# A change to a kernel

A Trainium2 kernel in Tile. Each change is traced through the code before it is run; then its result is given, and at the end why.

## The inputs

From the reference program:

~~~python
D_MODEL = 1024
BATCH = 1
SEQ = 1024
DEPTH = 1
N_MIXERS = 2
EPS = 1e-6
GDN_QK_HEADS = 8
GDN_V_HEADS = 16
GDN_HEAD_DIM = 128
GDN_CONV = 4
GDN_CHUNK = 64
GDN_QK_W = GDN_QK_HEADS * GDN_HEAD_DIM
GDN_V_W = GDN_V_HEADS * GDN_HEAD_DIM
GDN_CONV_W = 2 * GDN_QK_W + GDN_V_W
GDN_IN = GDN_CONV_W + GDN_V_W + 2 * GDN_V_HEADS
NSA_HEADS = 16
NSA_GROUPS = 4
NSA_HPG = NSA_HEADS // NSA_GROUPS
NSA_HEAD_DIM = 64
NSA_CMP_LEN = 32
NSA_CMP_STRIDE = 16
NSA_SLC_LEN = 64
NSA_TOP_K = 8
NSA_WINDOW = 512
NSA_QBLOCK = 128
NSA_Q_W = NSA_HEADS * NSA_HEAD_DIM
NSA_KV_W = NSA_GROUPS * NSA_HEAD_DIM
NSA_IN = 2 * NSA_Q_W + 6 * NSA_KV_W + 3 * NSA_HEADS
REL_BUCKETS = 32
REL_MAX_DIST = 128
NEG_INF = -1e30
N_HEADS_A = 4
HEAD_DIM_A = 64
W_A = N_HEADS_A * 2 * HEAD_DIM_A
N_HEADS_B = 4
HEAD_DIM_B = D_MODEL // 8
W_B = N_HEADS_B * HEAD_DIM_B
CONV_W = 4
Q_BLOCK = 128
MLSTM_CHUNK = 64
N_IN = 4 * W_A + 5 * W_B + 2 * N_HEADS_B + 2 * D_MODEL
_drawn_inputs = setup_inputs
def setup_inputs(seed=0):
    out = dict(first_inputs(seed))
    for name, value in second_inputs(seed + 1).items():
        if name != "x":
            out[name + "_2"] = value
    return out
def setup_inputs(seed=0):
    import zlib
    import numpy as np
    out = dict(_drawn_inputs(seed))
    spreads = {}
    factors = {'ada_b': 3.06}
    for name, (base, spread) in spreads.items():
        noise = np.random.default_rng([zlib.crc32(name.encode()), seed]).standard_normal(out[name].shape)
        drawn = base * np.exp(spread * noise) if base else spread * noise
        out[name] = jnp.asarray(drawn.astype(out[name].dtype))
    for name, factor in factors.items():
        out[name] = (out[name] * factor).astype(out[name].dtype)
    return out
~~~

## The kernel

This version passes the check below. Parts that the changes do not touch are left out, as marked.

~~~python
from collections import deque
from contextlib import ExitStack
import concourse.bass as bass
import concourse.tile as tile
from concourse import mybir
F32 = mybir.dt.float32
F32R = mybir.dt.float32r
AF = mybir.ActivationFunctionType
OP = mybir.AluOpType
PSUM = bass.MemoryType.PSUM
DRAM = bass.MemoryType.DRAM
T = 1024
D = 1024
EPS = 1e-6
HQ = 8
HV = 16
KD = D // 128
NCH = T // 128
def ap_of(a, offset, dims):
    return bass.AP(tensor=a.tensor, offset=a.offset + offset, ap=dims)
class Job:
    def __init__(self):
        self.done = self.ready = False
        self.out = None
class Pace:
    ENGINES = ("tensor", "vector", "scalar", "gpsimd", "sync")
    def __init__(self):
        self.t = dict.fromkeys(self.ENGINES, 0.0)
        self.dma = 0.0
        self.slots, self.seen, self.count = {}, {}, {}
        self.table = None
    def box(self, ap):
        t = ap.tensor
        if getattr(t, "cap_key", None) is None:
            return None
        if t.name not in self.seen:
# ... lines 37 to 69 stand in the diff
            n *= c
# ... lines 71 to 77 stand in the diff
        if eng == "scalar":
            f = args.get("func", None)
            load = 0.0
            if f is not None and f not in (AF.Copy, AF.Square):
# ... lines 82 to 92 stand in the diff
        if kw.get("accum_out") is not None:
            outs.append(kw["accum_out"])
# ... lines 95 to 101 stand in the diff
        if op == "dma_start":
            n = 4
            for _, c in outs[0].ap:
                n *= c
            self.t[eng] = start + 0.05
            self.dma = max(self.dma, start) + n / 190e3
            end = self.dma + 2.0
# ... lines 109 to 116 stand in the diff
        self.net, self.name, self.eng = net, name, eng
    def __getattr__(self, op):
# ... lines 119 to 128 stand in the diff
                PROBE[r.ins.name] = (self.name, op, *x, plan[-1])
# ... lines 130 to 135 stand in the diff
        for e in Pace.ENGINES:
            setattr(self, e, Engine(net, e, getattr(nc, e)))
# ... lines 138 to 162 stand in the diff
        self.cp = pool(name="consts", bufs=1)
        self.hp = pool(name="acts", bufs=16)
        self.wp = pool(name="weights", bufs=3)
        self.dp = pool(name="scratch", bufs=1, space=DRAM)
        self.pp = pool(name="pproj", bufs=2, space=PSUM)
        self.gp = pool(name="psmall", bufs=2, space=PSUM)
# ... lines 169 to 176 stand in the diff
    def ps(self, name="g"):
        return self.gp.tile([128, 512], F32, name=name, tag="g")
    def pss(self, name):
# ... lines 180 to 197 stand in the diff
            try:
                next(self.cur.gen)
# ... lines 200 to 222 stand in the diff
        if not job.ready:
            self.hot.flush()
    def wspec(self, w, row0, col0, m, n, stride):
        spec = dict(w=w, row0=row0, col0=col0, m=m, n=n, stride=stride, idx=len(self.wseq))
        self.wseq.append(spec)
# ... lines 228 to 232 left out
            raw = self.wp.tile([128, 512], F32, name="wraw", tag="wraw")
# ... lines 234 to 258 left out
    def mm3(self, out, wt, mv, start, stop):
        nc = self.nc
# ... lines 261 to 267 stand in the diff
        def gen():
            a = acts()
            ps = self.pp.tile([128, 1024], F32, name="proj", tag="pp")
            k = 0
            for s in specs:
                wt = self.wget(s)
                for kk in range(s["n"]):
                    if kk == 1:
                        self.wnext(s)
                    for h in halves:
                        self.mm3(ps[:m, h * 512:h * 512 + 512], wt[kk], a[k][h], k == 0, k == nk - 1)
                        if not (k == nk - 1 and h == halves[-1]):
                            yield
# ... lines 281 to 286 stand in the diff
        return job
    def by_halves(self, *jobs):
        for j in jobs:
            for _ in range(8):
                next(j.gen)
                yield
        for j in jobs:
# ... lines 294 to 335 left out
    def p(self, name, k=None):
        n, m = self.col[name]
        return self.par[:, n:n + m] if k is None else self.par[:, n + k:n + k + 1]
    def modulated(self):
        nc, i = self.nc, self.i
        cond = self.const([128, KD], "cond")
        nc.scalar.activation(cond, self.p("c"), AF.Silu)
        self.mod = self.const([128, 24], "mod")
# ... lines 344 to 350 stand in the diff
            nc.scalar.activation(junk, x, AF.Square, accum_out=rstat[:, t:t + 1])
        tiles = []
        for cols in range(2):
            for part in range(2):
                for kk in range(0, KD, 2):
                    n = len(tiles) % 8
                    w = self.sp.tile([128, 2, 512], F32, name="adaw", tag="v" if n < 4 else "qT" if n < 6 else "kT",
# ... lines 358 to 368 left out
        self.hid = []
        def ada(cols):
            p, pr = self.pss("ada"), self.pss("adar")
            t = self.sp.tile([128, 2048], F32, name="adacc", tag="U", bufs=1)
            acc, row = t[:, :512], t[:, 512:1024]
# ... lines 374 to 406 left out
        for _ in ada(0):
# ... lines 408 to 414 left out
        for _ in ada1:
# ... lines 416 to 420 left out
        def load(ct, k0):
# ... lines 422 to 424 left out
        def product(ct, k0):
            if k0 == 0:
                sums[ct] = self.sp.tile([128, 128], F32, name="adga", tag="adga", bufs=4)
            for k in range(4):
                c = cond[:, k0 + k:k0 + k + 1]
                if k0 + k:
                    nc.vector.scalar_tensor_tensor(sums[ct], w[0][:, k], c, sums[ct], op0=OP.mult, op1=OP.add)
                else:
                    nc.vector.tensor_scalar(sums[ct], w[0][:, k], c, None, op0=OP.mult)
        def add(c0):
            p = self.ps()
            for q in range(4):
                nc.tensor.matmul(p[:, q:q + 1], sums[c0 + q], self.ones[:, 0:1], start=True, stop=True)
            m = slice(16 + c0, 20 + c0)
            nc.vector.tensor_tensor(self.mod[:, m], p[:, :4], self.p("ada_b")[:, m], OP.add)
        def item(f, *a):
# ... lines 441 to 449 stand in the diff
        if shift is None:
            nc.vector.tensor_scalar(v, p, scale, None, op0=OP.mult)
        else:
            nc.vector.tensor_scalar(v, p, scale, shift, op0=OP.mult, op1=OP.add)
        nc.scalar.copy(hi, v)
        self.split_lo(lo, v, hi)
    def gates(self, job):
        nc, i = self.nc, self.i
        ba = job.out
# ... lines 459 to 481 left out
        self.gc = a3("gc")
# ... lines 483 to 517 left out
    def delta_consts(self):
        nc = self.nc
        self.V = self.sp.tile([128, 16, 128], F32, name="Vinv", bufs=1)
# ... lines 521 to 525 left out
    def conv_items(self, dst, ps, wcol):
        nc = self.nc
        def tap(t, a, b):
            d = 3 - t
            a = max(a, d)
            return lambda: nc.vector.scalar_tensor_tensor(dst[:, a:b], ps[:, a - d:b - d], wcol(t), dst[:, a:b],
                                                          op0=OP.mult, op1=OP.add)
# ... lines 533 to 569 stand in the diff
        E = S["E"]
        yield from self.drain(self.cold)
        yield from self.wait(job)
        self.wlo_eng = nc.vector
        for e in E:
            nc.scalar.activation(e, e, AF.Exp)
        kT = S["kT"] = job.out
# ... lines 577 to 579 left out
        U = sp.tile([128, 2, 8, 128], F32, name="U", tag="U", bufs=1)
        def evac(q, p):
# ... lines 582 to 609 left out
    def k_norm(self, j):
        S = self.G[j]
        S["knrm"] = self.sp.tile([128, 8], F32, name="knrm", tag="st_kn")
        self.nc.scalar.activation(S["knrm"], S["ssk"], AF.Sqrt, bias=self.eps)
    def prep_v(self, j, jobs):
        nc, sp, S = self.nc, self.sp, self.G[j]
        v = S["v"] = [sp.tile([128, 4, 256], F32, name="v", tag="v", bufs=4) for _ in range(2)]
        for a in range(2):
            yield from self.wait(jobs[a])
            def evac(q, p):
                nc.vector.tensor_tensor(v[q][:, :, a * 128:(a + 1) * 128], p.rearrange("p (n d) -> p n d", d=128),
                                        S["knrm"][:, 4 * q:4 * q + 4][:, :, None].to_broadcast([128, 4, 128]), OP.mult)
            yield from self.token_major(jobs[a].out, evac, 1)
    def prep_q(self, j, job):
        nc, sp, S = self.nc, self.sp, self.G[j]
        yield from self.wait(job, 10)
        qT = S["qT"] = job.out
        ssq = S["ssq"] = sp.tile([128, 8], F32, name="ssq", tag="st_ssq")
        junk = sp.tile([128, 128], F32, name="junk", tag="junk", bufs=4)
        def evac(q, p):
# ... lines 630 to 637 left out
                nc.tensor.matmul(p[:, n * 128:(n + 1) * 128], S["kT"][:, ch], qT[:, ch], start=True, stop=True)
# ... lines 639 to 642 left out
    def blocks(self, S):
        nc, sp = self.nc, self.sp
        U = S["U"]
        Ul = sp.tile([64, 32, 32], F32, name="Ul", tag="Ul", bufs=1)
# ... lines 647 to 656 left out
        def row(r):
            m = 31 - r
            t = tmp[:, :(r + 1) * m].rearrange("p (s c) -> p s c", c=m)
            def f():
                self.wlo_eng = None
# ... lines 662 to 669 stand in the diff
            nc.sync.dma_start(vtd, Ul)
        self.cold.extend([(outp, 1.2)])
        S["blk"] = vd, vtd
    def levels_in(self, j):
        nc, S = self.nc, self.G[j]
        yield from self.drain(self.cold)
# ... lines 676 to 682 left out
    def levels(self, j):
        nc, sp, S = self.nc, self.sp, self.G[j]
        V, VT, U = self.V, self.VT, S["U"]
# ... lines 686 to 726 left out
    def scan(self, j, fill):
        nc, sp, S = self.nc, self.sp, self.G[j]
# ... lines 729 to 742 left out
                nc.tensor.matmul(pk[:, :256], S["kT"][:, ch], st, start=True, stop=True)
                nc.tensor.matmul(pk[:, 256:], S["qT"][:, ch], st, start=True, stop=True)
# ... lines 745 to 782 left out
                nc.tensor.matmul(po[:, sl[a]], S["E"][a][:, n], w[:, sl[a]], start=True, stop=True)
# ... lines 784 to 789 left out
    def finish(self, j, zjobs):
        nc, sp, S = self.nc, self.sp, self.G[j]
# ... lines 792 to 808 left out
        for a in range(2):
            z = zjobs[a].out
            for q in range(2):
# ... lines 812 to 816 left out
                if j == HQ - 1 and q == 0:
# ... lines 818 to 823 stand in the diff
        del self.G[j]
# ... lines 825 to 888 stand in the diff
                else:
                    self.o_load(8, 4, "U", 1)
                yield from self.prep_q(j + 1, Q[j + 1])
    def bcast(self, src, width, name, pool, **kw):
        t = pool.tile([128, width], F32, name=name, **kw)
        self.nc.sync.dma_start(t, ap_of(src, 0, [[0, 128], [1, width]]))
# ... lines 895 to 901 left out
    def o_load(self, h0, n, tag, bufs):
        t = self.sp.tile([128, n, 512], F32, name="oraw", tag=tag, bufs=bufs)
        for k in range(n):
            self.nc.sync.dma_start(t[:, k], self.odram[h0 + k][:, :512])
            self.oraw[0, h0 + k] = t[:, k]
# ... lines 907 to 914 stand in the diff
            self.nc.sync.dma_start(t, self.odram[h][:, r * 512:(r + 1) * 512])
            self.oraw[r, h] = t
    def osplit(self, r, h):
        if h < HV and (r, h) not in self.osp:
            self.oload(r, h)
            t = self.act_slot("ohl")
            self.nc.scalar.copy(t[:, :512], self.oraw[r, h])
            self.split_lo(t[:, 512:], self.oraw[r, h], t[:, :512])
            self.osp[r, h] = (t[:, :512], t[:, 512:])
    def out_jobs(self):
# ... lines 925 to 929 left out
        def psum(r, g):
            t = [self.pp.tile([128, 1024], F32, name="yps", tag="pp") for _ in range(2)]
            ps[r, g] = [t[c // 2][:, (c % 2) * 512:(c % 2) * 512 + 512] for c in range(4)]
        def evac(r, ct, p):
            y = self.yT[r, ct] = self.sp.tile([128, 512], F32, name="yT", tag="yT", bufs=8)
            self.nc.scalar.activation(y, p, AF.Copy, scale=self.mod[:, 16 + ct:17 + ct])
        def rounds(r, g, hs, ahead):
            for h in hs:
                hi, lo = self.wget(spec[r, g, h])[0]
                for c in range(4):
# ... lines 940 to 945 left out
                    if h == HV - 1 and c % 2:
                        for e in (c - 1, c):
                            evac(r, 4 * g + e, ps[r, g][e])
# ... lines 949 to 955 stand in the diff
        def split1(h):
# ... lines 957 to 960 left out
        def split_h2(h):
            if 1 <= h <= KD:
                self.h2split(h - 1, 0)
        def gen_a():
            psum(0, 0)
            for h in range(3):
                self.osplit(0, h)
            yield from rounds(0, 0, range(HV - 2), split0)
        def gen_b():
            yield from rounds(0, 0, range(HV - 2, HV), lambda h: None)
            psum(0, 1)
# ... lines 972 to 978 left out
        self.out_a, self.out_b, self.out_c = Job(), Job(), Job()
        self.out_a.gen, self.out_b.gen, self.out_c.gen = gen_a(), gen_b(), gen_c()
# ... lines 981 to 985 left out
        self.h2[k][r] = (t[:, :512], t[:, 512:])
    def out_phase(self):
        sp = self.sp
        self.fg = self.bcast(self.i["final_g"], 1024, "fg", sp, bufs=1)
        self.xdram = [self.dp.tile([128, 1024], F32, name=f"xdram{t}") for t in range(NCH)]
        self.h2 = [[None, None] for _ in range(KD)]
# ... lines 992 to 998 left out
    def norm_tokens(self, r):
        nc, sp = self.nc, self.sp
        x = []
        for q in range(4):
            x.append(sp.tile([128, 1024], F32, name="x1", tag="x1", bufs=4))
            nc.sync.dma_start(x[q], self.i["x"][0, (4 * r + q) * 128:(4 * r + q + 1) * 128, :])
# ... lines 1005 to 1011 stand in the diff
                p = self.ps()
# ... lines 1013 to 1016 left out
                nc.vector.tensor_tensor(xg, xg, p, OP.add)
# ... lines 1018 to 1033 left out
        for q in range(4):
            nc.vector.tensor_scalar(x[q], x[q], r1[:, q:q + 1], None, op0=OP.mult)
            h.append(sp.tile([128, 1024], F32, name="h2", tag="h2", bufs=4))
# ... lines 1037 to 1042 left out
        for k in range(KD):
# ... lines 1044 to 1047 left out
            nc.vector.tensor_scalar(v, p, self.p("norm_pre", k), None, op0=OP.mult)
            self.hv[k, r] = v
            if r:
                self.h2split(k, 1)
            yield 1
    def pin(self, col0, evac, m=128, halves=(0, 1)):
        return self.product(self.i["w_in_2"], col0, m, 6664, lambda: self.h2, evac, halves)
    def t4(self, name, tag, bufs=2):
        return self.sp.tile([128, 1024], F32, name=name, tag=tag, bufs=bufs)
    def token_major(self, xT, evac, fill):
        for q in range(2):
            p = self.ps()
            for n in range(4):
                self.nc.tensor.transpose(p[:, n * 128:(n + 1) * 128],
                                         xT[:, (4 * q + n) * 128:(4 * q + n + 1) * 128], self.ident)
            evac(q, p)
            yield fill
    def block2_jobs(self):
        nc, i = self.nc, self.i
        def plain(col0, tag, bufs, kind, m=128):
            def evac(ps, job):
                job.out = self.t4(tag, tag, bufs)
                dst, src = job.out[:m], ps[:m]
                if kind == "dve":
                    return [(lambda: nc.vector.tensor_copy(dst, src), 1.2)]
                return [(lambda: nc.scalar.activation(dst, src, kind), 0.5)]
            return self.pin(col0, evac, m)
        def first(col0, half, kind, store):
            def evac(ps, job):
                if half == 0:
                    store[col0] = self.mp.tile([128, 1024], F32, name="first", tag="M")
                job.out = store[col0]
                s = slice(512 * half, 512 * half + 512)
                return [(lambda: nc.scalar.activation(job.out[:, s], ps[:, s], kind), 0.5)]
            return self.pin(col0, evac, halves=(half,))
        def convd(col0, tag, c):
            def evac(ps, job):
                job.out = self.t4(tag, tag)
                return self.conv_items(job.out, ps, lambda t: self.p("conv_qk", t * 8 + c))
            return self.pin(col0, evac)
# ... lines 1088 to 1090 left out
        self.igfg = plain(4608, "prob", 4, AF.Copy, 8)
        self.pre.append([first(c, 1, k, store) for c, k in kinds])
        self.ajobs = [self.pre[1]]
        for h in range(1, 4):
            o = h * 128
            self.ajobs.append([plain(o, "qT", 2, AF.Copy), plain(512 + o, "kT", 2, "dve"),
                               plain(1024 + o, "xT", 2, AF.Copy), plain(1536 + o, "zT", 2, AF.Silu)])
        self.mjobs = []
        for h in range(4):
            o = h * 128
            self.mjobs.append([convd(2560 + o, "kT", 4 + h), plain(3072 + o, "xT", 2, AF.Copy),
                               convd(2048 + o, "qT", h), plain(3584 + o, "xT", 2, AF.Sigmoid),
                               plain(4096 + o, "zT", 2, AF.Silu)])
        self.merged, self.gates2 = {}, {}
        self.cjobs = []
        def gate(ct, br):
            def evac(ps, job):
                g = (self.t4("gate", "gate", 3) if ct or br else
                     self.gp0.tile([128, 1024], F32, name="gate0", tag="gate0"))
                self.gates2[ct, br] = g
                r = [(lambda: nc.scalar.activation(g, ps, AF.Sigmoid), 0.6)]
                if (ct, br) == (7, 1):
# ... lines 1113 to 1116 left out
        def branch(ct, br):
            def evac(ps, job):
# ... lines 1119 to 1123 left out
                eng = nc.vector if ct == 7 else nc.gpsimd
# ... lines 1125 to 1128 left out
        for ct in range(8):
# ... lines 1130 to 1165 left out
    def attention(self, h):
        nc, sp = self.nc, self.sp
        jobs = self.ajobs[h]
        for j in jobs[:3]:
            yield from self.wait(j)
        qT, kT, vT = (j.out for j in jobs[:3])
        if h:
            nc.vector.tensor_scalar(self.bias, self.bias, 0.25, None, op0=OP.mult)
        v = sp.tile([128, 8, 128], F32, name="vtok", tag="vt")
        yield from self.token_major(vT, lambda q, p: nc.scalar.copy(
            v[:, 4 * q:4 * q + 4].rearrange("p n d -> p (n d)"), p), 1)
        y = sp.tile([128, 8, 128], F32, name="y", tag="y", bufs=1)
        ssy = sp.tile([128, 8], F32, name="ssy", tag="ssy")
        sums = sp.tile([128, 2, 8], F32, name="sums", tag="sums")
        junk = sp.tile([128, 128], F32, name="junk", tag="junk", bufs=4)
        prob, pTs = {}, {}
        def scores(i, c):
            S = 128 * (i + 1)
            d = slice(64 * c, 64 * c + 64)
            t = prob[i, c] = self.t4("prob", "prob", 4)[:, :S]
# ... lines 1186 to 1202 left out
        def transposes(i):
            pT = pTs[i] = sp.tile([128, 8, 128], F32, name="pT", tag="pT")
            for q in range(0, i + 1, 4):
# ... lines 1206 to 1210 left out
                dst = pT[:, q:q + m].rearrange("p n c -> p (n c)")
# ... lines 1212 to 1246 left out
        yield from self.wait(jobs[3])
        yield from self.head_out(self.ya, y, ro, self.na[:, h:h + 1], jobs[3].out)
    def head_out(self, store, y, ro, w, zT):
        nc = self.nc
        for q, eng in ((0, nc.vector), (1, nc.gpsimd)):
# ... lines 1252 to 1255 left out
        def evac(q, p):
# ... lines 1257 to 1260 left out
    def mlstm_gates(self):
        nc, sp, i = self.nc, self.sp, self.i
        tl = lambda shape, name, tag=None, bufs=1: sp.tile(shape, F32, name=name, tag=tag or name, bufs=bufs)
        yield from self.wait(self.igfg)
        g = self.igfg.out[:8]
        bi = tl([4, 1], "b_i")
# ... lines 1267 to 1332 left out
    def mlstm(self, h):
        nc, sp = self.nc, self.sp
        jobs = self.mjobs[h]
# ... lines 1336 to 1345 left out
        yield from self.wait(jobs[0])
        kT = jobs[0].out
        yield from self.token_major(kT, lambda q, p: nc.vector.tensor_copy(flat(kt, q), p), 1)
        yield from self.wait(jobs[1])
        yield from self.token_major(jobs[1].out, lambda q, p: nc.scalar.copy(
            v1[:, 4 * q:4 * q + 4, :128], p.rearrange("p (n d) -> p n d", d=128)), 1)
        yield from self.wait(jobs[2])
        qT = jobs[2].out
        yield from self.wait(jobs[3])
        yield from self.token_major(jobs[3].out, lambda q, p: nc.scalar.copy(flat(ot, q), p), 1)
        y = sp.tile([128, 8, 128], F32, name="y", tag="y", bufs=1)
        ssy = sp.tile([128, 8], F32, name="ssy", tag="ssy")
        junk = sp.tile([128, 128], F32, name="junk", tag="junk", bufs=4)
        st, P = {}, {}
        def ahead(n):
            ch = slice(n * 128, (n + 1) * 128)
            p = self.pss("kq")
            nc.tensor.matmul(p[:, :128], kT[:, ch], qT[:, ch], start=True, stop=True)
# ... lines 1364 to 1376 left out
        def out(n):
# ... lines 1378 to 1380 left out
            nm = sp.tile([128, 129], F32, name="nm", tag="nm")
# ... lines 1382 to 1396 left out
        for n in range(NCH):
            if n + 1 < NCH:
# ... lines 1399 to 1403 left out
        yield 4
# ... lines 1405 to 1411 stand in the diff
        self.queue.extend(self.ajobs[1])
        yield from self.mlstm_gates()
        for h in range(4):
            if h:
                self.queue.extend(self.ajobs[h + 1] if h < 3 else self.mjobs[0])
# ... lines 1417 to 1423 left out
    def merge(self):
        nc, sp = self.nc, self.sp
        self.yacts = []
        self.queue.extend(self.cjobs[1:])
        for y in self.ya + self.yb:
            hi, lo = (sp.tile([128, 1024], F32R, name=x, tag="ysp", bufs=16) for x in ("yhi", "ylo"))
            nc.scalar.copy(hi, y)
            for c, eng in ((0, nc.vector), (1, nc.gpsimd)):
                s = slice(512 * c, 512 * c + 512)
                self.split_lo(lo[:, s], y[:, s], hi[:, s], eng)
# ... lines 1434 to 1439 stand in the diff
        def split(k):
# ... lines 1441 to 1453 left out
        def load(t):
            X[t] = self.mp.tile([128, 1024], F32, name="xr", tag="M")
            nc.sync.dma_start(X[t], self.xdram[t])
        def step(t, k, c, p):
            s = slice(t * 128, (t + 1) * 128)
            self.mm3(p, (self.macts[k][0][:, s], self.macts[k][1][:, s]), wo[k, c], k == 0, k == KD - 1)
# ... lines 1460 to 1509 left out
    def run(self):
        with self.tc.manual_schedule():
            with self.work("delta") as self.sp:
                self.pump(self.block1())
            self.mp = self.ctx.enter_context(self.tc.tile_pool(name="mid", bufs=8, reuse_waits="tile"))
            with self.work("outp") as self.sp:
                self.pump(self.out_phase())
            self.gp0 = self.ctx.enter_context(self.tc.tile_pool(name="gate0", bufs=1, reuse_waits="tile"))
            with self.work("heads") as self.sp:
                self.pump(self.heads())
            with self.work("merge") as self.sp:
                self.pump(self.merge())
            with self.work("final") as self.sp:
                self.final()
# ... lines 1524 to 1529 left out
def kernel(**inputs):
# ... lines 1531 to 1534 left out
    arrays, ins = {}, {}
    for name in _INS:
        a = np.ascontiguousarray(inputs[name])
        arrays[f"in_{name}"] = a
        ins[name] = nc.dram_tensor(f"in_{name}", a.shape, mybir.dt.from_np(a.dtype), kind="ExternalInput").ap()
# ... lines 1540 to 1544 left out
~~~

## The check

Each version is built for the chip and then run in the instruction-level simulator with its race detector on. The run must end, and the outputs must be finite and agree with the reference within bounds. A version can fail by a data race, a semaphore race, a deadlock, NaN or inf, wrong values, a read of memory that it has not written, or a refusal by the build. The simulator fills memory that was never written with NaN and refuses most reads of bytes that still belong to an earlier tile. Tile gives a tile its slot at its first write; tiles of one tag take their slots in the order in which the code first writes them, while other ready work may be reordered; a deadlock over slots is found when the kernel is built. The race detector takes semaphore waits and drains, with what follows from them, as order. Queue order serves between TensorE's matmuls and transposes, except in the row-tile case below; on another engine it does not order a compute instruction's write after an earlier compute instruction's read, whatever the distance. It also counts as data races, when nothing orders them, two engines on one PSUM bank and 32-partition quadrant, reads included; two matmuls from different row tiles of one tiling mode into one bank and quadrant; and two Pool instructions in which different Q7 cores both read or both write the same 16 partitions, the cores being counted from each operand's start partition. A wait on an engine's compute instruction covers its earlier compute instructions. Most reads of SBUF or PSUM bytes last written under another tensor's name are refused, padding included.

## Change 1, to the kernel above

~~~diff
--- before.py
+++ after.py
@@ -37,33 +37,43 @@
             k = str(t.cap_key)
             n = self.count[k] = self.count.get(k, -1) + 1
             slot = k, n % (t.bufs or t.tag_meta.bufs)
-            free = max((max(a[4:]) for a in self.slots.get(slot, ())), default=0.0)
-            self.slots[slot] = self.seen[t.name] = [[0, 1 << 30, 0, 1 << 30, 0.0, free]]
+            free = max((max(a[4:6]) for a in self.slots.get(slot, ())), default=0.0)
+            self.slots[slot] = self.seen[t.name] = [[0, 1 << 30, 0, 1 << 30, 0.0, free, None]]
         span = lambda dims: 1 + sum((c - 1) * s for s, c in dims)
+        if bass.MemoryType.PSUM in str(ap.space):
+            return self.seen[t.name], 0, 1, 0, 1
         if bass.MemoryType.DRAM in str(ap.space):
             return self.seen[t.name], 0, 1, ap.offset, ap.offset + span(ap.ap)
         (stride, rows), cols = ap.ap[0], ap.ap[1:]
         p, f = divmod(ap.offset, stride)
         return self.seen[t.name], p, p + rows, f, f + span(cols)
-    def ready(self, boxes, write):
+    def ready(self, eng, boxes, write):
         r = 0.0
         for tile_, p0, p1, f0, f1 in boxes:
             for a in tile_:
                 if a[0] < p1 and p0 < a[1] and a[2] < f1 and f0 < a[3]:
-                    r = max(r, a[4], a[5] if write else 0.0)
+                    t = max(a[4], a[5]) if write else a[4]
+                    if a[6] != eng:
+                        r = max(r, t + self.latency(a[6], eng))
+                    elif eng != "tensor":
+                        r = max(r, a[4] + SELF.get(eng, 0.0))
         return r
-    def note(self, boxes, t, write):
+    def there(self, ap):
+        return self.ready(None, [self.box(ap)], False)
+    def latency(self, src, dst):
+        return 0.27 if dst == "tensor" else 0.2 if src == "tensor" else 0.14
+    def note(self, eng, boxes, t, write):
         for tile_, p0, p1, f0, f1 in boxes:
             if write:
                 tile_[:] = [a for a in tile_ if not (p0 <= a[0] and a[1] <= p1 and f0 <= a[2] and a[3] <= f1)]
-                tile_.append([p0, p1, f0, f1, t, 0.0])
+                tile_.append([p0, p1, f0, f1, t, 0.0, eng])
                 continue
             for a in tile_:
-                if a[:4] == [p0, p1, f0, f1]:
+                if a[:4] == [p0, p1, f0, f1] and a[6] == eng:
                     a[5] = max(a[5], t)
                     break
             else:
-                tile_.append([p0, p1, f0, f1, 0.0, t])
+                tile_.append([p0, p1, f0, f1, 0.0, t, eng])
     def cost(self, eng, op, outs, ins, args):
         n = 1
         for _, c in outs[0].ap[1:]:
@@ -71,7 +81,7 @@
         k = n / 1000
         if eng == "tensor":
             if op == "transpose":
-                return 0.84 * k
+                return 0.85 * k
             return (0.42 if ins[0].dtype == F32R else 1.68) * k
         if eng == "vector":
             return 0.07 + 1.04 * k + (0.06 if op == "scalar_tensor_tensor" else 0)
@@ -82,11 +92,11 @@
                 g = AF.Exp if f == AF.Exp else f
                 load = 0.0 if g == self.table else 1.28
                 self.table = g
-            return load + 0.08 + 0.84 * k + (0.09 if len(outs) > 1 else 0)
+            return load + (0.15 if len(ins) > 1 else 0.08) + 0.83 * k + (0.09 if len(outs) > 1 else 0)
         if op == "memset":
             return 0.05 + 0.83 * k
         return 0.6 + 1.7 * k if op == "tensor_scalar" else 0.15 + 2.1 * k
-    def plan(self, args, kw):
+    def plan(self, eng, args, kw):
         aps = [a for a in (*args, *kw.values()) if isinstance(a, bass.AP)]
         outs = [kw["out"] if "out" in kw else aps[0]]
         ins = [a for a in aps if a is not outs[0]]
@@ -95,7 +105,8 @@
             ins = [a for a in ins if a is not outs[1]]
         box = lambda x: [b for b in map(self.box, x) if b]
         bo, bi = box(outs), box(ins)
-        return outs, ins, bo, bi, max(self.ready(bo, True), self.ready(bi, False))
+        psum = box([a for a in ins if bass.MemoryType.PSUM in str(a.space)])
+        return outs, ins, bo, bi, max(self.ready(eng, bo + psum, True), self.ready(eng, bi, False))
     def issue(self, eng, op, args, kw, plan):
         outs, ins, bo, bi, ready = plan
         start = max(self.t[eng], ready)
@@ -109,8 +120,9 @@
         else:
             f = dict(func=args[2]) if op == "activation" else {}
             end = self.t[eng] = start + self.cost(eng, op, outs, ins, f)
-        self.note(bo, end + 0.06, True)
-        self.note(bi, end, False)
+        src = "dma" if op == "dma_start" else eng
+        self.note(src, bo, end, True)
+        self.note(src, bi, end, False)
         return start, end
 class Engine:
     def __init__(self, net, name, eng):
@@ -119,10 +131,16 @@
         f = getattr(self.eng, op)
         def run(*args, **kw):
             net, pace = self.net, self.net.pace
-            plan = pace.plan(args, kw)
-            if self.name == "tensor":
-                while net.auto and plan[-1] > pace.t["tensor"] + net.slack and net.fill():
+            plan = pace.plan(None if self.name == "sync" else self.name, args, kw)
+            if net.auto:
+                start = plan[-1]
+                slack = SLACK[self.name]
+                while start > pace.t["tensor"] + slack and net.fill():
                     pass
+                if start > pace.t["tensor"] + slack:
+                    if self.name == "tensor":
+                        pace.t["tensor"] = start
+                    net.defer()
             r = f(*args, **kw)
             x = pace.issue(self.name, op, args, kw, plan)
             if PROBE is not None:
@@ -130,6 +148,9 @@
             return r
         return run
 PROBE = None
+SLACK = dict(tensor=0.0, vector=3.0, scalar=3.0, gpsimd=3.0, sync=3.0)
+SELF = dict(vector=0.12, scalar=0.03, gpsimd=0.1)
+SLK = (0.5, 0.4, 0.0)
 class Paced:
     def __init__(self, net, nc):
         self.nc = nc
@@ -138,25 +159,33 @@
     def __getattr__(self, name):
         return getattr(self.nc, name)
 class Work:
-    def __init__(self):
-        self.q, self.last = deque(), 0
+    def __init__(self, pace, slack):
+        self.q, self.pace, self.slack = deque(), pace, slack
     def extend(self, items):
-        for f, cost, *wait in items:
-            self.q.append((f, cost, wait[0] if wait else 0))
-    def run(self, n, credit):
-        while self.q and credit > 0 and n >= self.last + self.q[0][2]:
-            f, cost, _ = self.q.popleft()
-            f()
-            self.last = n
-            credit -= cost
-        return credit
+        for f, eng, *after in items:
+            if not isinstance(eng, str):
+                nm = f.__code__.co_names
+                eng = "vector" if "vector" in nm else "scalar" if "scalar" in nm else "gpsimd" if "gpsimd" in nm else "vector"
+            self.q.append((f, eng, after[0] if after else None))
+    def due(self):
+        f, eng, after = self.q[0]
+        t = self.pace.t
+        return t[eng] <= t["tensor"] + self.slack and (after is None or self.pace.there(after()) <= t["tensor"])
+    def run(self, force=False):
+        n = 0
+        while self.q and (force or self.due()):
+            self.q.popleft()[0]()
+            n += 1
+            if force:
+                break
+        return n
     def flush(self):
         while self.q:
             self.q.popleft()[0]()
 class Net:
     def __init__(self, ctx, tc, ins, out):
         self.ctx, self.tc = ctx, tc
-        self.pace, self.auto, self.slack = Pace(), False, 0.3
+        self.pace, self.auto, self.slack = Pace(), False, 0.0
         self.nc = Paced(self, tc.nc)
         self.i, self.out = ins, out
         pool = lambda **kw: ctx.enter_context(tc.tile_pool(**kw))
@@ -169,8 +198,9 @@
         self.gs = pool(name="pscan", bufs=2, space=PSUM)
         self.queue = deque()
         self.cur = None
-        self.hot, self.cold, self.lazy = Work(), Work(), Work()
-        self.credit, self.rate, self.n = 0.0, 0.6, 0
+        self.hot, self.cold, self.lazy = (Work(self.pace, x) for x in SLK)
+        self.order = [self.cold, self.hot, self.lazy]
+        self.n, self.past = 0, set()
         self.wlo_eng = None
         self.wseq, self.wn = [], 0
         self.alt = 0
@@ -180,18 +210,19 @@
         return self.gs.tile([128, 512], F32, name=name, tag="s")
     def act_slot(self, name):
         return self.hp.tile([128, 1024], F32R, name=name, tag="H")
-    def big(self, name):
-        tag, bufs = self.bigtag
-        return self.sp.tile([128, 1024], F32, name=name, tag=tag, bufs=bufs)
+    def big(self, tag):
+        return self.sp.tile([128, 1024], F32, name=tag, tag=tag, bufs=2)
     def const(self, shape, name, dt=F32):
         return self.cp.tile(shape, dt, name=name)
     def split_lo(self, lo, full, hi, eng=None):
         if eng is None:
-            self.alt += 1
-            eng = self.nc.gpsimd if self.alt % 2 else self.nc.vector
+            t = self.pace.t
+            eng = self.nc.gpsimd if t["gpsimd"] + 0.6 < max(t["vector"], t["tensor"]) else self.nc.vector
         eng.tensor_tensor(lo, full, hi.bitcast(F32), OP.subtract)
     def step(self):
+        auto, self.auto = self.auto, False
         self.n += 1
+        t = self.pace.t["tensor"]
         if self.cur is None and self.queue:
             self.cur = self.queue.popleft()
         if self.cur is not None:
@@ -200,23 +231,38 @@
             except StopIteration:
                 self.cur.done = True
                 self.cur = None
-        self.credit = min(self.credit + self.rate, 2 * self.rate)
-        for work in (self.hot, self.cold, self.lazy):
-            self.credit = work.run(self.n, self.credit)
+        n = self.defer()
+        if not n and t == self.pace.t["tensor"]:
+            for w in self.order:
+                if w.run(True):
+                    break
+        self.auto = auto
+    def defer(self):
+        auto, self.auto = self.auto, False
+        n = sum(w.run() for w in self.order)
+        self.auto = auto
+        return n
+    def fill(self):
+        t = self.pace.t["tensor"]
+        if self.cur is None and not self.queue:
+            return False
+        self.step()
+        return self.pace.t["tensor"] > t
     def pump(self, main):
         for n in main:
-            for _ in range(n or 0):
-                self.step()
+            if not self.auto:
+                for _ in range(n or 0):
+                    self.step()
     def wait(self, job, lag=5):
         n = self.n
         while not job.ready:
             assert self.n - n < 1000
-            yield 1
-        if n < self.n:
-            yield lag
+            self.step()
+        return ()
     def drain(self, work):
         while work.q:
-            yield 1
+            self.step()
+        return ()
     def need(self, job):
         while not job.done:
             self.step()
@@ -261,7 +307,7 @@
         nc.tensor.matmul(out, wt[0], mv[0], start=start, stop=False)
         nc.tensor.matmul(out, wt[0], mv[1], start=False, stop=False)
         nc.tensor.matmul(out, wt[1], mv[0], start=False, stop=stop)
-    def product(self, w, col0, m, stride, acts, evac, halves=(0, 1), hook=None):
+    def product(self, w, col0, m, stride, acts, evac, halves=(0, 1), hook=None, after=None):
         job = Job()
         nk = w.shape[-2] // 128
         specs = [self.wspec(w, q * 128, col0, m, min(4, nk - q), stride) for q in range(0, nk, 4)]
@@ -281,6 +327,8 @@
                     if hook:
                         hook(k)
                     k += 1
+            while after and after not in self.past:
+                yield
             self.hot.extend(evac(ps, job))
             self.hot.extend([(lambda: setattr(job, "ready", True), 0)])
         job.gen = gen()
@@ -344,7 +392,8 @@
         self.xs = []
         rstat = self.const([128, NCH], "rstat")
         for t in range(NCH):
-            x = self.sp.tile([128, 1024], F32, name="xin", tag="t4" if t < 4 else "E", bufs=4)
+            x = self.sp.tile([128, 1024], F32, name="xin", tag="vT" if t < 2 else "z" if t < 4 else "E",
+                             bufs=2 if t < 4 else 4)
             nc.sync.dma_start(x, i["x"][0, t * 128:(t + 1) * 128, :])
             self.xs.append(x)
             junk = self.pp.tile([128, 1024], F32, name="junk", tag="pp")
@@ -441,9 +490,9 @@
             return lambda: f(*a)
         for ct in range(KD):
             for k0 in (0, 4):
-                self.lazy.extend([(item(load, ct, k0), 0.1, 2), (item(product, ct, k0), 0.8, 12)])
+                self.lazy.extend([(item(load, ct, k0), 0.1), (item(product, ct, k0), 0.8, lambda: w[0])])
             if ct % 4 == 3:
-                self.lazy.extend([(item(add, ct - 3), 0.1, 10)])
+                self.lazy.extend([(item(add, ct - 3), 0.1)])
     def split_scaled(self, hi, lo, p, scale, shift=None):
         nc = self.nc
         v = self.sp.tile([128, 512], F32, name="spl", tag="ktok", bufs=2)
@@ -533,37 +582,44 @@
         return ([(lambda: nc.scalar.activation(dst, ps, AF.Copy, scale=wcol(3)), 0.9)]
                 + [(tap(t, a, a + 512), 0.6) for t in (2, 1, 0) for a in (0, 512)]
                 + [(lambda: nc.scalar.activation(dst, dst, AF.Silu), 0.6)])
-    def chan(self, col0, ct, alloc):
+    def chan(self, col0, ct, alloc, after):
         def evac(ps, job):
             job.out = alloc()
             return self.conv_items(job.out, ps, lambda t: self.convw[:, t * 32 + ct:t * 32 + ct + 1])
-        return self.product(self.i["gdn_w_in"], col0, 128, 6176, lambda: self.hid, evac)
+        return self.product(self.i["gdn_w_in"], col0, 128, 6176, lambda: self.hid, evac,
+                            after=after if after[1] >= 0 else None)
     def job_k(self, j):
-        return self.chan(1024 + j * 128, 8 + j, lambda: self.sp.tile([128, 1024], F32, name="kT", tag="kT", bufs=2))
+        return self.chan(1024 + j * 128, 8 + j, lambda: self.sp.tile([128, 1024], F32, name="kT", tag="kT", bufs=2),
+                         ("scan", j - 2))
     def job_q(self, j):
-        return self.chan(j * 128, j, lambda: self.sp.tile([128, 1024], F32, name="qT", tag="qT", bufs=2))
+        return self.chan(j * 128, j, lambda: self.sp.tile([128, 1024], F32, name="qT", tag="qT", bufs=2),
+                         ("scan", j - 2))
     def job_v(self, h):
-        return self.chan(2048 + h * 128, 16 + h, lambda: self.big("vT"))
+        return self.chan(2048 + h * 128, 16 + h, lambda: self.big("vT"), ("v", h // 2 - 1))
     def job_z(self, h):
         def evac(ps, job):
             job.out = self.big("z")
             return [(lambda: self.nc.scalar.activation(job.out, ps, AF.Silu), 0.6)]
         def hook(k):
             if h == HV - 1 and k > 1:
+                while self.cold.q:
+                    self.cold.run(True)
                 self.osplit(0, k - 2)
-        return self.product(self.i["gdn_w_in"], 4096 + h * 128, 128, 6176, lambda: self.hid, evac, hook=hook)
+        return self.product(self.i["gdn_w_in"], 4096 + h * 128, 128, 6176, lambda: self.hid, evac, hook=hook,
+                            after=("finish", h // 2 - 1) if h > 1 else None)
     def prep_e(self, j):
         nc = self.nc
         S = self.G[j] = {}
         S["E"] = []
         def item(e, n, s):
-            return lambda: nc.gpsimd.tensor_scalar(e[:, n], e[:, n], s, s, op0=OP.min, op1=OP.subtract), 0.8
+            eng, name = (nc.gpsimd, "gpsimd") if j else (nc.vector, "vector")
+            return lambda: eng.tensor_scalar(e[:, n], e[:, n], s, s, op0=OP.min, op1=OP.subtract), name, lambda: e
         for a in range(2):
             h = 2 * j + a
             e = self.sp.tile([128, 8, 128], F32, name="E", tag="E", bufs=4)
             nc.sync.dma_start(e, ap_of(self.gdram, h * 128, [[0, 128], [16 * 128, 8], [1, 128]]))
             S["E"].append(e)
-            self.cold.extend((*item(e, n, self.gc[:, n, h:h + 1]), 0 if a or n else 5) for n in range(NCH))
+            self.cold.extend(item(e, n, self.gc[:, n, h:h + 1]) for n in range(NCH))
     def prep_k(self, j, job):
         nc, sp = self.nc, self.sp
         S = self.G[j]
@@ -662,8 +718,8 @@
                 nc.vector.tensor_tensor(t, Vl[:, 0:r + 1, r:r + 1].to_broadcast([64, r + 1, m]),
                                         Ul[:, r:r + 1, r + 1:].to_broadcast([64, r + 1, m]), OP.mult)
                 nc.vector.tensor_tensor(Vl[:, 0:r + 1, r + 1:], Vl[:, 0:r + 1, r + 1:], t, OP.subtract)
-            return f, 0.13 + 2 * (r + 1) * m * 0.00104
-        self.cold.extend((*row(r), 0 if r else 16) for r in range(31))
+            return f
+        self.cold.extend((row(r), "vector", lambda: Ul) for r in range(31))
         def outp():
             nc.vector.tensor_copy(Ul.rearrange("p c s -> p s c"), Vl)
             nc.sync.dma_start(vd, Vl)
@@ -818,6 +874,8 @@
                     h = 2 * j + a
                     self.oraw[0, h] = zq
                     for k in range(h + 1):
+                        if k == 4:
+                            self.o_last()
                         self.osplit(0, k)
                 yield 1
             nc.sync.dma_start(self.odram[2 * j + a], z)
@@ -825,64 +883,66 @@
     def work(self, name):
         return self.tc.tile_pool(name=name, bufs=2, reuse_waits="tile")
     def block1(self):
-        self.bigtag = ("t4", 4)
         self.consts()
         self.delta_consts()
         def ev(ps, job):
-            job.out = self.big("ba")
+            job.out = self.big("vT")
             return [(lambda: self.nc.scalar.copy(job.out[:32], ps[:32]), 0.5)]
         ba = self.product(self.i["gdn_w_in"], 6144, 32, 6176, lambda: self.hid, ev)
         K, Q, V, Z = {}, {}, {}, {}
-        K[0], V[0], Q[0], K[1] = self.job_k(0), [self.job_v(0), self.job_v(1)], self.job_q(0), self.job_k(1)
+        K[0], Z[0] = self.job_k(0), [self.job_z(0), self.job_z(1)]
+        V[0], Q[0], K[1] = [self.job_v(0), self.job_v(1)], self.job_q(0), self.job_k(1)
         for x in (2, 1):
             self.wseq[x]["idx"] = 3 - x
         self.wseq[1:3] = self.wseq[2:0:-1]
         both = Job()
         both.gen = self.by_halves(ba, K[0])
-        first = [both, *V[0], Q[0], K[1]]
-        order = []
+        jobs = [both, *Z[0], *V[0], Q[0], K[1]]
         for j in range(HQ):
-            Z[j] = [self.job_z(2 * j), self.job_z(2 * j + 1)]
-            o = []
-            if j + 1 < HQ:
+            if j:
+                Z[j] = [self.job_z(2 * j), self.job_z(2 * j + 1)]
+                jobs += Z[j][:1 if j == HQ - 1 else 2]
+            if j < HQ - 1:
                 V[j + 1] = [self.job_v(2 * j + 2), self.job_v(2 * j + 3)]
-                o += V[j + 1]
+                jobs += V[j + 1]
+                Q[j + 1] = self.job_q(j + 1)
+                jobs.append(Q[j + 1])
                 if j + 2 < HQ:
                     K[j + 2] = self.job_k(j + 2)
-                    o.append(K[j + 2])
-                Q[j + 1] = self.job_q(j + 1)
-                o.append(Q[j + 1])
-            order.append(o)
+                    jobs.append(K[j + 2])
         self.out_jobs()
-        order[HQ - 1].append(self.out_a)
         self.block2_jobs()
-        self.queue.extend(first + Z[0])
+        self.queue.extend(jobs)
         yield from self.modulated()
+        self.auto = True
         yield from self.wait(ba)
         yield from self.gates(ba)
         self.prep_e(0)
         yield from self.prep_k(0, K[0])
         self.k_norm(0)
         yield from self.prep_v(0, V[0])
+        self.past.add(("v", 0))
         yield from self.levels_in(0)
         yield from self.prep_q(0, Q[0])
         yield from self.levels(0)
         self.prep_e(1)
+        self.order = [self.hot, self.cold, self.lazy]
         yield from self.prep_k(1, K[1])
         for j in range(HQ):
-            self.queue.extend(order[j])
             yield from self.scan(j, 2)
+            self.past.add(("scan", j))
             if j + 1 < HQ:
                 yield from self.levels_in(j + 1)
             yield from self.finish(j, Z[j])
+            self.past.add(("finish", j))
             if j + 2 < HQ:
                 self.prep_e(j + 2)
             elif j + 1 < HQ:
                 self.o_prefetch()
+                self.queue.extend((Z[HQ - 1][1], self.out_a))
             if j + 1 < HQ:
-                self.queue.extend(Z[j + 1])
-                v = self.prep_v(j + 1, V[j + 1])
-                yield from v
+                yield from self.prep_v(j + 1, V[j + 1])
+                self.past.add(("v", j + 1))
                 yield from self.levels(j + 1)
                 if j + 2 < HQ:
                     yield from self.prep_k(j + 2, K[j + 2])
@@ -907,8 +967,11 @@
     def o_prefetch(self):
         self.oraw = {}
         def item(h, tag):
-            return lambda: self.o_load(h, 2, tag, 4), 0.1, 3
+            return lambda: self.o_load(h, 2, tag, 4), "sync"
         self.cold.extend(item(h, tag) for h, tag in ((0, "v"), (2, "v"), (4, "E"), (6, "E")))
+    def o_last(self):
+        if (0, 12) not in self.oraw:
+            self.o_load(12, 2, "v", 4)
     def oload(self, r, h):
         if h < HV and (r, h) not in self.oraw:
             t = self.sp.tile([128, 512], F32, name="oraw", tag="oraw", bufs=5)
@@ -949,7 +1012,7 @@
                     yield
         def split0(h):
             if h == 3:
-                self.o_load(12, 2, "v", 4)
+                self.o_last()
             for d in (1, 2):
                 if (0, h + d) in self.oraw:
                     self.osplit(0, h + d)
@@ -1005,7 +1068,7 @@
         ss = sp.tile([128, 2, 2, 4], F32, name="ss1", tag="ss1")
         for g in range(2):
             while (r, 4 * g + 3) not in self.yT:
-                yield 1
+                self.step()
             yield 2
             s = slice(g * 512, (g + 1) * 512)
             for q in range(4):
@@ -1405,7 +1468,6 @@
         yield from self.wait(jobs[4])
         yield from self.head_out(self.yb, y, ro, self.p("norm_b", h), jobs[4].out)
     def heads(self):
-        self.bigtag = ("prob", 4)
         self.ya, self.yb = [], []
         self.att_consts()
         self.queue.extend([self.igfg, *self.pre[1]])
@@ -1434,6 +1496,7 @@
             self.yacts.append([(hi[:, :512], lo[:, :512]), (hi[:, 512:], lo[:, 512:])])
             yield 3
         self.need(self.cjobs[-1])
+        self.auto = False
     def final(self):
         nc, i, sp = self.nc, self.i, self.sp
         wo, X = {}, {}
~~~

### Trace

1. The diff, hunk by hunk.
- `Pace.box/ready/note/cost/plan/issue`: host timing model; records gain a seventh field `eng`; PSUM boxes collapse to one cell.
- `Engine.run`: any engine call with `net.auto` set may emit queued jobs (`fill`) and deferred items (`defer`) before itself.
- `Work`: pacing by model time, with an `after` access pattern and `force`.
- `Net`: `order` cold, hot, lazy; `past`; `big(tag)` with `bufs=2`; `split_lo` engine by load; `wait` and `drain` step directly.
- `product`: `after` gate before `evac`.
- `xin`: tags "vT" (2) and "z" (2) replace "t4"; "E" (4) stays.
- Lazy items: the counts are dropped, and `product` gets `lambda: w[0]`.
- `chan`, `job_*`: gates; the hook of z15 drains `cold`.
- `prep_e`: VectorE for j = 0. `blocks`: rows wait on `Ul`.
- `finish`, `split0`: `o_last`, tag "v".
- `block1`: the queue at once but for z15 and `out_a`, Z[0] before V[0], `ba` in "vT", `auto = True`.
- `norm_tokens` steps directly; `bigtag` removed; `merge` clears `auto`.

2. Do the host functions run? All three record constructors have seven fields and `a[4:6]` skips the name. `wait` and `drain` return `()`, which `yield from` accepts. `setattr(job, "ready", True)` names no engine and falls to "vector". `there` would fail on a `None` box, but `e` and `Ul` are pool tiles, and `w[0]` is evaluated only once `load` has been popped ahead of it. All printed `big` calls pass "vT" or "z". `PSUM in str(ap.space)` has the form of the DRAM line beside it. No exception follows from the printed lines.

3. Can emission stall? `step` ends with `if not n and t == self.pace.t["tensor"]: ... w.run(True)`, so a step without TensorE progress forces one item. `fill` returns False when the tensor clock stands still, which ends the loop in `run`. A job blocked in `while after and after not in self.past: yield` stops the queue, so each wait is set against the queue.
- Queue: both, Z0, V0, Q0, K1, V1, Q1, K2, Z1, V2, Q2, K3, Z2, ...
- `wait(V[0])`, `wait(Q[0])`, `wait(K[1])`: everything ahead is ungated (`h // 2 - 1 = -1`, `j - 2 < 0`, `h > 1` false).
- j = 0: `prep_v(1)` needs ("v",0), added. `prep_k(2)` needs ("scan",0), added. Q1 is ungated.
- j = 3: `finish(3)` waits for Z3, behind V3 ("v",2), Q3 ("scan",1), K4 ("scan",2) and its own ("finish",2), all added in trips 1 and 2.
- j = 6: Z6 needs ("finish",5); V7 needs ("v",6) from trip 5; Q7 needs ("scan",5). z14 and z15 need ("finish",6), added before `scan(7)`.
Every gate is set before the matching wait, so `assert self.n - n < 1000` is not reached through a gate.

4. Slots of "vT" (2). Write order: xin0, xin1, ba, v0, v1, v2. ba follows xin0, whose readers lie in `modulated`. v0 follows xin1. v1 takes ba's slot and is ungated; `ba` is read in `gates`. Could v1's evacuation be emitted before those reads? Between lie the rest of `both`, z0, z1, v0 and v1, each 8 × 2 = 16 steps of three 512-column F32R matmuls, 3 × 0.42 × 0.512 = 0.65 model µs a step and about 10 µs a job, so 40 µs or more. `fill` advances only until an operand is ready minus slack. The reads of `ba` (lines 459 to 517) are left out; printed lines show no 40 µs wait ahead of them. v2 and v3 follow v0 and v1, and ("v",0) is added after both `token_major` passes. That closes the steady state.

5. Slots of "z", "kT", "qT" (2 each). z0 and z1 follow xin2 and xin3; z2 waits for ("finish",0), emitted after `dma_start(self.odram[2 * j + a], z)`. K2 follows K0, read by `scan(0)` and by `prep_q(0)` earlier. Q2 follows Q0 under ("scan",0). A blocked job holds one "pp" slot of two and no second job starts. The `adaw` tiles on "qT" and "kT" precede K0's evacuation, since `modulated` finishes with `auto` False. Space: "t4" 4 × 4 KiB becomes 2 × 4 + 2 × 4 KiB, equal. No tag shows two `bufs` values in the printed lines.

6. Tag "H" (16 slots), each `hid` pair held until z15's matmuls of its step. The hook at step k splits head k − 2 for k = 2 to 7, heads 0 to 5, reading `self.oraw[0, k - 2]`. z15 is queued after `o_prefetch()`, and the hook drains `cold` first, so `oraw` 0 to 7 exist and `oload` adds nothing. Its spec was dropped from `jobs` by `[:1 if j == HQ - 1 else 2]`, yet created at j = 7 before `out_jobs()`: spec order z14, z15, out matches execution. For earlier jobs, creation order K0, Z0, V0, Q0, K1, then V, Q, K equals the queue, and `wget` finds its prefetch.

7. Prefetch slots. `o_load` on "v" (4): v(6) pair, then heads 0–1 and 2–3, then v(7) pair, then `o_last`. In cold the loads are due once the sync clock is within cold's slack of TensorE's; a `defer` or `step` of `prep_v(7)` then likely emits them. The v(7) tiles are declared earlier but first written after `wait(jobs[a])`; if V7 is already ready, the first transposes call `defer` only when stalled, so the order within "v" may differ. With `finish(6)` done, at most four tiles (two loads, v(7) pair) are live either way. "E": E(6) is released by scan(6), E(7) live, two loads fit. `o_last` is a fifth "v" tile: at `h == 3` of `out_a`, heads 0 to 3 have been split by the hook, and at `k == 4` in `finish` heads 0 to 3 are split by the same loop. A slot is free in both. It reads `odram[12]`, `odram[13]`, written in `finish(6)`. The guard `(0, 12) not in self.oraw` prevents a second load.

8. Do nested emissions disturb PSUM? Jobs write "pp"; with `auto` set the main stream uses "g" and "s". Lazy `add` takes `self.ps()` on "g" (2 slots) and can now land between a main transpose and its evacuation: one main tile plus `add` makes two, and `add` reads its tile at once. With two main "g" tiles live it would need a third; the section where that might be (levels) is left out, and `add` occurs twice in the kernel. `step` and `defer` clear `auto`, so `add` itself is atomic. Its four `start=True, stop=True` columns are single matmuls.

9. Cold readers of shared tiles. `row(r)` reads `Ul` and `tmp`; `levels_in` drains `cold` before reading `vd`, `vtd`. `prep_k` drains before `activation(e, e, AF.Exp)`. VectorE `tensor_scalar` on SBUF `e` with two fp32 pointer scalars is legal. `split_lo` may choose GpSimd: `hi`, `lo`, `v`, `oraw` are SBUF, full 128 partitions; the Trainium skill, "PSUM — Partial Sum Buffer", bars only PSUM operands there. `wlo_eng` was not changed.

10. Later phases run with `auto` True until `merge` ends. Jobs there are ungated and share two-slot tags ("qT", "kT", "xT"). In `mlstm`, jobs 1 and 3 share "xT" and are queued a head ahead, as the attention jobs are: `ajobs[h + 1]` writes the second slot while head h holds the first. `mjobs[0]` during attention(3) needs "xT" twice while vT(3) holds one; vT(3) is read by `token_major` at the start of the head, three jobs before job 3's evacuation. The queueing of `mjobs[h + 1]` is left out. In `out_phase`, `self.step()` drives `yT` production, forced when idle.

11. Weighing. Semaphores come from Tile, so a reorder threatens slot deadlock at build rather than races. Block 1's gates close every printed reuse. The remaining exposure is deadlock: v1 taking ba's slot, `add` on "g", and ungated jobs running ahead in the heads phase, each possible, none shown. The riskiest new access is the v(j+2) evacuation into "vT", closed by `self.past.add(("v", j + 1))` with the `while after` gate. The forecast is a pass, with deadlock the likeliest alternative.

Verdict before the run: it passes the check (chance of passing: 60 in 100).

### Result

The version deadlocked.

~~~text
DeadlockException: Deadlock detected!
Tile proj_1212 (needed by I-1217, InstMatmult from kernel.py::144) is waiting for a slot of tag 'pp' of pool 'pproj' (bufs=2); all of that tag's slots are held by proj_1024, proj_1121.
Tile wraw_1480 (needed by I-1481, InstDMACopy from kernel.py::144) is waiting for a slot of tag 'wraw' (without tag= or offset=, a tile's tag is its name) of pool 'weights' (bufs=3); all of that tag's slots are held by wraw_1215, wraw_1274, wraw_1319.
If the tiles on a line above must be live at the same time, raise bufs= for their tag or give some of them another tag.
  line 1604, in kernel: with tile.TileContext(nc) as tc:
~~~

## Trying a fix

Step 3 checks the forcing line, `fill` and the gates but not the "pp" slots, and step 5 assumes that pending evacuations cannot outlast the two "pp" slots. The message says otherwise: proj_1212 cannot make its first write, I-1217, while proj_1024 and proj_1121 hold both. The message does not say which jobs these are. `hot.extend(evac(ps, job))` only queues the reads. `due` releases them by `t[eng] <= t["tensor"] + self.slack`, and force applies only if TensorE stood still, so a third job's tile may be written first. The old credit emitted them within a few steps. Reads emitted behind work that needs that job's matmuls, or behind wraw_1480, whose three slots wraw_1215, wraw_1274 and wraw_1319 hold, never run. One repair is to emit the oldest holder's evacuation before a third tile is written. The job's start knows that moment; `psum`, which takes both slots, needs the same.

~~~diff
--- before.py
+++ after.py
@@ -202,4 +202,5 @@
         self.order = [self.cold, self.hot, self.lazy]
         self.n, self.past = 0, set()
+        self.held = deque()
         self.wlo_eng = None
         self.wseq, self.wn = [], 0
@@ -314,4 +315,9 @@
         def gen():
             a = acts()
+            if len(self.held) > 1:
+                old = self.held.popleft()
+                while not old.ready:
+                    self.hot.run(True)
+            self.held.append(job)
             ps = self.pp.tile([128, 1024], F32, name="proj", tag="pp")
             k = 0
@@ -992,4 +998,5 @@
         ps = {}
         def psum(r, g):
+            self.hot.flush()
             t = [self.pp.tile([128, 1024], F32, name="yps", tag="pp") for _ in range(2)]
             ps[r, g] = [t[c // 2][:, (c % 2) * 512:(c % 2) * 512 + 512] for c in range(4)]
~~~

With two earlier jobs in `held`, the oldest is made ready before the next tile is created, so every "pp" write follows the emitted reads of its slot. The forced loop ends, because that job has already extended `hot`. Space is unchanged. Forced evacuations can reach "vT", "kT" or "xT" before a main-stream reader is emitted, and lazy `add` may still want a third "g" tile. Those left-out sections keep the odds near even. Chance of passing: 54 in 100.

The patched version passed the check.

The run confirms that the deadlock is gone and nothing else fails the check; the patched version was not run on a chip. The patch cures the fault. It forces the oldest holder's evacuation out early, so pacing by `due()` is given up there, and `psum` empties all of `hot`. No run tested the `psum` flush alone, so it is not proven. Which jobs own the tiles is not shown, and what the evacuations queue behind was a guess at left-out lines.

## Why change 1 failed

The deciding rule is in the code: "pp" has `bufs=2`, so the first matmul of the job two later waits for a job's PSUM readers. None of those readers may stand behind work that waits for that matmul. Emitting them before it secures this, unless they, or work ahead of them on their engine, need a slot whose last reader is emitted later, behind that matmul.

Before the change, credit protected these lines. `hot` ran first at 0.6 a step, and a conv evacuation costs 0.9 + 6 × 0.6 + 0.6 = 5.1, about 9 of the next job's 16 steps. More `bufs` would not fit: the PSUM pools already fill 4 + 2 + 2 = 8 banks, the total in the Trainium skill, "PSUM — Partial Sum Buffer".

On a chip. The build stops while the instructions are being ordered, so no program exists and nothing reaches a chip.

The trace in hindsight. Step 5 dismissed the tag in one line: "A blocked job holds one "pp" slot of two and no second job starts." That covers only a job spinning on `after`; it leaves out jobs whose generator has ended while their readers wait in `hot`. No step listed what left with `self.credit = min(self.credit + self.rate, 2 * self.rate)`. Step 3 quoted the forcing line without noting its converse: a step in which TensorE advances forces nothing. Step 11's "Block 1's gates close every printed reuse" is false: the gates do not cover the reuse of "pp".

The message involves none of the three exposures in step 11, and the patched version passed with no line aimed at any of them.

To carry over. When a change alters how deferred evacuations are paced, check for each PSUM tag of N slots that some line forces a tile's readers to be emitted before the first write N allocations later, or that nothing ahead of those readers waits for that write. A fixed per-step budget may have been the only such guarantee.
